# A change to a kernel

A Trainium2 kernel in Tile. Each change is traced through the code before it is run; then its result is given, and at the end why.

## The inputs

From the reference program:

~~~python
D_MODEL = 2048
BATCH = 1
SEQ = 256
DEPTH = 1
CHUNK = 64
EPS = 1e-6
A_HEAD_DIM = 64
A_WIDTH = D_MODEL // 2
A_HEADS = A_WIDTH // A_HEAD_DIM
A_LEFT_CHUNKS = 8
A_BAND = (A_LEFT_CHUNKS + 1) * CHUNK
MAX_REL = 128
N_REL = 2 * MAX_REL + 1
B_WIDTH = D_MODEL - A_WIDTH
B_GROUPS = 8
B_GROUP_DIM = B_WIDTH // B_GROUPS
B_BLOCK = 128
IN_WIDTH = 3 * A_WIDTH + 2 * B_WIDTH
D_FF = 5504
N_MOD = 9
kernel_name = "hybrid_chunk_attn_gmlp_macaron_block"
_first_inputs = setup_inputs
_narrow_inputs = setup_inputs
~~~

The reference program's inputs, by name, type and shape:

~~~text
x: float32 [1, 256, 2048]
c: float32 [1, 2048]
w_ada: float32 [1, 2048, 18432]
b_ada: float32 [1, 18432]
ffn1_pre_g: float32 [1, 2048]
ffn1_post_g: float32 [1, 2048]
ffn1_w_gu: float32 [1, 2048, 11008]
ffn1_w_down: float32 [1, 5504, 2048]
mix_pre_g: float32 [1, 2048]
mix_post_g: float32 [1, 2048]
w_in: float32 [1, 2048, 5120]
rel_bias: float32 [1, 16, 257]
ln_v_g: float32 [1, 1024]
ln_v_b: float32 [1, 1024]
w_s: float32 [1, 8, 128, 128]
b_s: float32 [1, 8, 128]
g_out_a: float32 [1, 1024]
g_out_b: float32 [1, 1024]
w_out: float32 [1, 2048, 2048]
ffn2_pre_g: float32 [1, 2048]
ffn2_post_g: float32 [1, 2048]
ffn2_w_gu: float32 [1, 2048, 11008]
ffn2_w_down: float32 [1, 5504, 2048]
~~~

## The kernel

This version passes the check below. Parts that the changes do not touch are left out, as marked.

~~~python
import math
from contextlib import ExitStack
import numpy as np
import concourse.bass as bass
import concourse.tile as tile
from concourse import mybir
from concourse.masks import make_identity
from concourse._compat import with_exitstack
F32 = mybir.dt.float32
F32R = mybir.dt.float32r
AF = mybir.ActivationFunctionType
ALU = mybir.AluOpType
AX = mybir.AxisListType
P = 128
D = 2048
KT = D // P
S = 256
NT = S // P
FF = 5504
AW = 1024
# ... lines 21 to 23 left out
CH = 512
CHUNKS = [(c, min(CH, FF - c)) for c in range(0, FF, CH)]
# ... lines 26 to 32 left out
SH, SC, GT = (0, 3, 6), (1, 4, 7), (2, 5, 8)
@with_exitstack
def block_kernel(ctx: ExitStack, tc: tile.TileContext, a: dict, out: bass.AP):
    nc = tc.nc
    PSUM = bass.MemoryType.PSUM
    const = ctx.enter_context(tc.tile_pool(name="const", bufs=1))
    yp = ctx.enter_context(tc.tile_pool(name="yp", bufs=1))
    hp = ctx.enter_context(tc.tile_pool(name="hp", bufs=1))
    wraw = ctx.enter_context(tc.tile_pool(name="wraw", bufs=3))
    wsp = ctx.enter_context(tc.tile_pool(name="wsp", bufs=4))
    adap = ctx.enter_context(tc.tile_pool(name="adap", bufs=2))
    sm = ctx.enter_context(tc.tile_pool(name="sm", bufs=4))
    pmm = ctx.enter_context(tc.tile_pool(name="pmm", bufs=6, space=PSUM))
    ptr = ctx.enter_context(tc.tile_pool(name="ptr", bufs=2, space=PSUM))
    uid = [0]
    def nm(s):
        uid[0] += 1
        return f"{s}_{uid[0]}"
    dr = ctx.enter_context(tc.tile_pool(name="dr", bufs=1, space=bass.MemoryType.DRAM))
    x_dram = dr.tile([S, D], F32, tag="x1", name="x1")
    xs = ExitStack()
    xp = xs.enter_context(tc.tile_pool(name="xp1", bufs=1))
    def load_x(xp, src):
        res = [xp.tile([P, D], F32, tag=f"x{t}", name=nm(f"x{t}")) for t in range(NT)]
        for t in range(NT):
# ... lines 58 to 65 stand in the diff
    nc.sync.dma_start(bada, a["b_ada"])
    ident = const.tile([P, P], F32, tag="ident", name="ident")
    make_identity(nc, ident)
    ones = const.tile([P, P], F32, tag="ones", name="ones")
    nc.gpsimd.memset(ones, 1.0)
    mhalf = const.tile([P, 1], F32, tag="mhalf", name="mhalf")
# ... lines 72 to 78 stand in the diff
        nc.tensor.matmul(ps, ah, wl, start=False, stop=False)
        nc.tensor.matmul(ps, al, wh, start=False, stop=stop)
    def load(src, off, n):
# ... lines 82 to 91 stand in the diff
    def rstd(ssq, n, width):
        tot = ssq
        if n > 1:
            tot = sm.tile([P, 1], F32, tag="tot", name=nm("tot"))
            nc.vector.tensor_reduce(tot, ssq, axis=AX.X, op=ALU.add)
        ms = sm.tile([P, 1], F32, tag="ms", name=nm("ms"))
        nc.vector.tensor_scalar(ms, tot, 1.0 / width, EPS, op0=ALU.mult, op1=ALU.add)
        r = sm.tile([P, 1], F32, tag="r", name=nm("r"), bufs=8)
        nc.gpsimd.tensor_tensor(r, ms, mhalf, op=ALU.pow)
        return r
    ada_queue = []
    def ada_block(m, kt):
        st = adap.tile([P, D], F32, tag="ada", name=nm("ada"))
        i = m * KT + kt
        nc.sync.dma_start(st, a["w_ada"][i * P:(i + 1) * P, :])
        nc.vector.tensor_tensor_reduce(
            out=st, in0=st, in1=c_bc, scale=1.0, scalar=bada[:, i:i + 1],
            op0=ALU.mult, op1=ALU.add, accum_out=mod[:, i:i + 1],
        )
    def gain(i, k0, k1):
        nc.vector.scalar_tensor_tensor(
            out=gmul[:, i * KT + k0:i * KT + k1], in0=mod[:, SC[i] * KT + k0:SC[i] * KT + k1],
            scalar=1.0, in1=vec[:, V_PRE[i] + k0:V_PRE[i] + k1], op0=ALU.add, op1=ALU.mult,
        )
    tick_acc = [0.0, 0.0]
    def tick():
        tick_acc[0] += tick_acc[1]
        while tick_acc[0] >= 1.0:
            tick_acc[0] -= 1.0
            if ada_queue:
                ada_block(*ada_queue.pop(0))
    def flush_ada():
        while ada_queue:
            ada_block(*ada_queue.pop(0))
    def gate(i, factor, gp):
        col = sm.tile([P, KT], F32, tag="gcol", name=nm("gcol"), bufs=1)
        nc.vector.scalar_tensor_tensor(
# ... lines 129 to 142 stand in the diff
                hp.tile([P, KT, S], F32R, tag="hlo", name=nm("hlo")))
    def split_act(h32, hi, lo):
        nc.scalar.copy(hi, h32)
        nc.vector.tensor_tensor(lo, h32, hi.bitcast(F32), op=ALU.subtract)
    def pre(i, x, t, ssq, h):
        hi, lo = h
        r = rstd(ssq, 4, D)
# ... lines 150 to 156 stand in the diff
            h32 = sm.tile([P, 4, P], F32, tag="h32", name=nm("h32"), bufs=2)
            for q in range(4):
                kt = 4 * j + q
                g1 = gmul[:, i * KT + kt:i * KT + kt + 1]
                s1 = mod[:, SH[i] * KT + kt:SH[i] * KT + kt + 1]
                if q % 2:
                    nc.scalar.activation(h32[:, q, :], ps[:, q, :], AF.Identity, bias=s1, scale=g1)
# ... lines 164 to 216 stand in the diff
                ah = ap_.tile([P, 4, P], F32R, tag=f"ah{t}", name=nm("ah"), bufs=2)
# ... lines 218 to 231 stand in the diff
                    k1 = min(nk, k0 + 2)
                    wh, wl = split(raw[:, k0 * CH:k1 * CH])
# ... lines 234 to 313 stand in the diff
        gain(0, kt, kt + 1)
        h32 = sm.tile([P, S], F32, tag="h32", name=nm("h32"), bufs=2)
# ... lines 316 to 340 stand in the diff
        ps = [[pmm.tile([P, CH], F32, tag="mm", name=nm("pj")) for _ in range(NT)] for _ in range(2)]
        for kt in range(0, KT, 2):
            raw = load(a["w_in"], win_off[0], 2048)
            win_off[0] += P * 2048
            tick()
            for q in range(2):
                wh, wl = split(raw[:, 1024 * q:1024 * (q + 1)])
                for b in range(2):
                    mv = (wh[:, b * CH:(b + 1) * CH], wl[:, b * CH:(b + 1) * CH])
                    for t in range(NT):
                        ts = slice(t * P, (t + 1) * P)
                        mm3(ps[b][t], (h[0][:, kt + q, ts], h[1][:, kt + q, ts]), mv, kt + q == 0, kt + q == KT - 1)
        return ps
    uv = [yp.tile([P, 2, AW], F32, tag=f"y{t}", name=nm("uv")) for t in range(NT)]
    with tc.tile_pool(name="bp", bufs=1) as bp:
        wst = bp.tile([P, GROUPS, P], F32, tag="wst", name="wst")
        nc.sync.dma_start(wst, a["w_s"])
        nc.gpsimd.memset(wst[64:128, :, 0:64], 0.0)
        lng = bp.tile([P, AW], F32, tag="lng", name="lng")
        nc.sync.dma_start(lng, a["ln_v_g"].partition_broadcast(P))
        lnb = bp.tile([P, AW], F32, tag="lnb", name="lnb")
        nc.sync.dma_start(lnb, a["ln_v_b"].partition_broadcast(P))
        ps = in_pair()
        for t in range(NT):
            v = uv[t][:, 1, :]
            for b in range(2):
                nc.scalar.activation(v[:, b * CH:(b + 1) * CH], ps[b][t], AF.Gelu)
            st = sm.tile([P, 2, 6], F32, tag="bst", name=nm("bst"), bufs=2)
            for b in range(2):
                nc.vector.bn_stats(st[:, b, :], v[:, b * CH:(b + 1) * CH])
            mv = sm.tile([P, 2], F32, tag="bmv", name=nm("bmv"), bufs=2)
            nc.vector.bn_aggr(mv, st)
            ve = sm.tile([P, 1], F32, tag="ms", name=nm("ve"))
            nc.vector.tensor_scalar(ve, mv[:, 1:2], EPS, None, op0=ALU.add)
            r = sm.tile([P, 1], F32, tag="r", name=nm("r"), bufs=8)
            nc.gpsimd.tensor_tensor(r, ve, mhalf, op=ALU.pow)
            nc.vector.tensor_scalar(v, v, mv[:, 0:1], r, op0=ALU.subtract, op1=ALU.mult)
            nc.vector.tensor_tensor(v, v, lng, op=ALU.mult)
            nc.vector.tensor_tensor(v, v, lnb, op=ALU.add)
        ps = in_pair()
        bsq = []
        for t in range(NT):
            u, v = uv[t][:, 0, :], uv[t][:, 1, :]
            for b in range(2):
                nc.scalar.activation(u[:, b * CH:(b + 1) * CH], ps[b][t], AF.Gelu)
            for j in range(2):
                zp = ptr.tile([P, 4, P], F32, tag="tr", name=nm("zp"))
                for q in range(4):
                    gi = 4 * j + q
                    nc.tensor.matmul(zp[:, q, :], wst[:, gi, :], v[:, gi * P:(gi + 1) * P], start=True, stop=True)
                for q in range(4):
                    gi = 4 * j + q
                    us = u[:, gi * P:(gi + 1) * P]
                    nc.vector.scalar_tensor_tensor(out=us, in0=zp[:, q, :], scalar=bt[:, gi:gi + 1], in1=us, op0=ALU.add, op1=ALU.mult)
# ... lines 395 to 400 stand in the diff
            nc.gpsimd.memset(kz[i][64:128, :, 0, :].bitcast(F32), 0.0)
            nc.gpsimd.memset(kz[i][0:64, :, 1, :].bitcast(F32), 0.0)
        oa = [at.tile([P, AW], F32, tag=f"oa{t}", name=f"oa{t}") for t in range(NT)]
        def load_bias(h0):
            bias = at.tile([P, 2, S], F32, tag="bias", name=nm("bias"), bufs=2)
            nc.sync.dma_start(bias, a["rel"][:, h0:h0 + 2, :])
            nc.gpsimd.memset(bias[0:64, :, S - 64:S], MASKED)
            return bias
        def qk_rows(ps, which, t, qt):
            row = at.tile([P, CH], F32, tag="row", name=nm("row"), bufs=2)
            ts = slice(t * P, (t + 1) * P)
            if which == 0:
                nc.scalar.mul(row, ps, 1.0 / math.sqrt(HD))
            else:
                nc.scalar.copy(row, ps)
            tp = ptr.tile([P, 4, P], F32, tag="tr", name=nm("qkt"))
            for q in range(4):
                nc.tensor.transpose(tp[:, q, :], row[:, q * P:(q + 1) * P], ident)
            if which == 0:
                nc.scalar.copy(qt[0][:, :, ts], tp)
                nc.vector.tensor_tensor(qt[1][:, :, ts], tp, qt[0][:, :, ts].bitcast(F32), op=ALU.subtract)
            else:
                for j in range(2):
                    ps_ = slice(64 * j, 64 * j + 64)
                    nc.scalar.copy(kz[0][ps_, :, j, ts], tp[ps_])
                    nc.vector.tensor_tensor(kz[1][ps_, :, j, ts], tp[ps_], kz[0][ps_, :, j, ts].bitcast(F32), op=ALU.subtract)
        def attend(gi, qt, vrow):
            for pr in range(4):
                bias = load_bias(gi * 8 + 2 * pr)
                for t in range(NT):
                    nk = P * (t + 1)
                    ts = slice(t * P, (t + 1) * P)
                    sp = pmm.tile([P, 2, S], F32, tag="mm", name=nm("sp"))
                    mm3(sp[:, :, :nk], (qt[0][:, pr, ts], qt[1][:, pr, ts]),
                        (kz[0][:, pr, :, :nk], kz[1][:, pr, :, :nk]), True, True)
                    sb = at.tile([P, 2, S], F32, tag="sb", name=nm("sb"), bufs=3)
                    mx = sm.tile([P, 2], F32, tag="mx", name=nm("mx"))
                    sumx = sm.tile([P, 2], F32, tag="sumx", name=nm("sumx"))
                    for j in range(2):
                        nc.vector.tensor_tensor_reduce(
                            out=sb[:, j, :nk], in0=sp[:, j, :nk], in1=bias[:, j, S - nk:S],
                            scale=-1.0, scalar=HUGE, op0=ALU.add, op1=ALU.min, accum_out=mx[:, j:j + 1],
                        )
                        nc.scalar.activation(sb[:, j, :nk], sb[:, j, :nk], AF.Exp, bias=mx[:, j:j + 1], scale=-1.0,
                                             accum_out=sumx[:, j:j + 1])
                    rs = sm.tile([P, 2], F32, tag="rs", name=nm("rs"))
                    nc.vector.reciprocal(rs, sumx)
                    pt = ptr.tile([P, 4, P], F32, tag="tr", name=nm("pt"))
                    nb = t + 1
                    for j in range(2):
                        for b in range(nb):
                            nc.tensor.transpose(pt[:, j * nb + b, :], sb[:, j, b * P:(b + 1) * P], ident)
                    pts = at.tile([P, 4, P], F32, tag="pts", name=nm("pts"), bufs=2)
                    nc.scalar.copy(pts[:, :2 * nb, :], pt[:, :2 * nb, :])
                    po = ptr.tile([P, 2, HD], F32, tag="tr", name=nm("po"))
                    for j in range(2):
                        hc = (2 * pr + j) * HD
                        for b in range(nb):
                            nc.tensor.matmul(po[:, j, :], pts[:, j * nb + b, :], vrow[b][:, hc:hc + HD],
                                             start=b == 0, stop=b == nb - 1)
                    for j in range(2):
                        hc = gi * CH + (2 * pr + j) * HD
                        nc.vector.tensor_scalar(oa[t][:, hc:hc + HD], po[:, j, :], rs[:, j:j + 1], None, op0=ALU.mult)
        def new_qt():
            return [at.tile([P, 4, S], F32R, tag=f"qt{i}", name=nm("qt")) for i in range(2)]
        def v_rows(ps):
            res = []
            for t in range(NT):
                vr = at.tile([P, CH], F32, tag=f"vr{t}", name=nm("vr"), bufs=2)
                nc.scalar.copy(vr, ps[t])
                res.append(vr)
            return res
# ... lines 473 to 476 left out
        for t in range(NT):
            qk_rows(pa[1][t], 1, t, None)
        pb = in_pair()
        vr = [v_rows(pb[i]) for i in range(2)]
        attend(0, qt, vr[0])
        pc = in_pair()
        qt = new_qt()
        for t in range(NT):
            qk_rows(pc[0][t], 0, t, qt)
        for t in range(NT):
            qk_rows(pc[1][t], 1, t, None)
        m = new_h()
        def merge(rows, k0, vcol):
            for t in range(NT):
                ts = slice(t * P, (t + 1) * P)
                for j in range(2):
                    tp = ptr.tile([P, 4, P], F32, tag="tr", name=nm("mt"))
                    for q in range(4):
                        nc.tensor.transpose(tp[:, q, :], rows[t][:, (4 * j + q) * P:(4 * j + q + 1) * P], ident)
                    h32 = sm.tile([P, 4, P], F32, tag="h32", name=nm("h32"), bufs=2)
                    nc.vector.tensor_tensor(h32, tp, vec[:, vcol + 4 * j:vcol + 4 * j + 4].unsqueeze(2).to_broadcast([P, 4, P]), op=ALU.mult)
                    ks = slice(k0 + 4 * j, k0 + 4 * j + 4)
                    split_act(h32, m[0][:, ks, ts], m[1][:, ks, ts])
        merge([uv[t][:, 0, :] for t in range(NT)], 8, V_GB)
        rb = [rstd(bsq[t], 1, AW) for t in range(NT)]
# ... lines 502 to 529 stand in the diff
            for j in range(2):
                junk = sm.tile([P, CH], F32, tag="xn", name=nm("junk"), bufs=2)
                nc.scalar.activation(junk, oa[t][:, j * CH:(j + 1) * CH], AF.Square, accum_out=sq[:, j:j + 1])
# ... lines 533 to 579 stand in the diff
def _down(w):
# ... lines 581 to 587 stand in the diff
    return [np.stack([v[k + q, :, c, :] for q in range(2) for c in pr], axis=1)
            for pr in pairs for k in range(ks[0], ks[1], 2)]
def _cols(v):
    return np.asarray(v).reshape(-1, P).T
def kernel(**inputs):
    import concourse.bacc as _bacc
    import concourse.tile as _tile
    from concourse import mybir as _mybir
    from concourse.bass_utils import run_bass_kernel_spmd as _run
    w = {k: np.asarray(v) for k, v in inputs.items()}
    dist = np.clip(P + np.arange(P)[:, None] - np.arange(S)[None, :], -MAX_REL, MAX_REL) + MAX_REL
    arrays = {
        "x": w["x"][0],
        "c": w["c"][0],
        "w_ada": w["w_ada"][0].T,
        "b_ada": _cols(w["b_ada"][0]),
# ... lines 604 to 610 stand in the diff
        "ln_v_g": w["ln_v_g"][0],
# ... lines 612 to 618 stand in the diff
    feeds, args = {}, {}
    for name, v in arrays.items():
        v = np.ascontiguousarray(v)
        feeds[f"in_{name}_dram"] = v
        args[name] = nc.dram_tensor(f"in_{name}_dram", v.shape, _mybir.dt.from_np(v.dtype), kind="ExternalInput").ap()
    out = nc.dram_tensor("out_0_dram", (S, D), _mybir.dt.float32, kind="ExternalOutput").ap()
    with _tile.TileContext(nc) as tc:
        block_kernel(tc, args, out)
    r = _run(nc, [feeds], core_ids=[0])
    return r.results[0]["out_0_dram"].reshape(1, S, D)
~~~

## The check

Each version is built for the chip and then run in the instruction-level simulator with its race detector on. The run must end, and the outputs must be finite and agree with the reference within bounds. A version can fail by a data race, a semaphore race, a deadlock, NaN or inf, wrong values, a read of memory that it has not written, or a refusal by the build. The simulator fills memory that was never written with NaN and refuses most reads of bytes that still belong to an earlier tile. Tile gives a tile its slot at its first write; tiles of one tag take their slots in the order in which the code first writes them, while other ready work may be reordered; a deadlock over slots is found when the kernel is built.

## Change 1, to the kernel above

~~~diff
--- before.py
+++ after.py
@@ -58,8 +58,9 @@
             nc.sync.dma_start(res[t], src[t * P:(t + 1) * P, :])
         return res
     x = load_x(xp, a["x"])
+    c_row = sm.tile([1, D], F32, tag="c_row", name="c_row", bufs=1)
+    nc.sync.dma_start(c_row, a["c"].unsqueeze(0))
     c_bc = const.tile([P, D], F32, tag="c_bc", name="c_bc")
-    nc.sync.dma_start(c_bc, a["c"].partition_broadcast(P))
     vec = const.tile([P, V_N], F32, tag="vec", name="vec")
     nc.sync.dma_start(vec, a["vec"])
     bada = const.tile([P, 9 * KT], F32, tag="bada", name="bada")
@@ -72,7 +73,10 @@
     nc.gpsimd.memset(mhalf, -0.5)
     mod = const.tile([P, 9 * KT], F32, tag="mod", name="mod")
     gmul = const.tile([P, 3 * KT], F32, tag="gmul", name="gmul")
-    nc.scalar.activation(c_bc, c_bc, AF.Silu)
+    for j in range(4):
+        ps = pmm.tile([P, CH], F32, tag="mm", name=nm("cps"))
+        nc.tensor.matmul(ps, ones[0:1, :], c_row[:, j * CH:(j + 1) * CH], start=True, stop=True)
+        nc.scalar.activation(c_bc[:, j * CH:(j + 1) * CH], ps, AF.Silu)
     def mm3(ps, st, mv, start, stop):
         (ah, al), (wh, wl) = st, mv
         nc.tensor.matmul(ps, ah, wh, start=start, stop=False)
@@ -82,10 +86,18 @@
         raw = wraw.tile([P, 2048], F32, tag="raw", name=nm("raw"))
         nc.sync.dma_start(raw[:, :n], src[off:off + P * n].rearrange("(p n) -> p n", p=P))
         return raw
+    slots = {"n": 0, "extra": None}
+    def slot(dt=F32R):
+        pool = wsp
+        if slots["extra"] is not None:
+            if slots["n"] % 7 >= 4:
+                pool = slots["extra"]
+            slots["n"] += 1
+        return (pool.tile([P, 1024], dt, tag="hi", name=nm("hi")),
+                pool.tile([P, 1024], dt, tag="lo", name=nm("lo")))
     def split(raw):
         n = raw.shape[1]
-        hi = wsp.tile([P, 1024], F32R, tag="hi", name=nm("hi"))
-        lo = wsp.tile([P, 1024], F32R, tag="lo", name=nm("lo"))
+        hi, lo = slot()
         nc.scalar.copy(hi[:, :n], raw)
         nc.vector.tensor_tensor(lo[:, :n], raw, hi[:, :n].bitcast(F32), op=ALU.subtract)
         return hi, lo
@@ -129,14 +141,14 @@
             out=col, in0=mod[:, GT[i] * KT:(GT[i] + 1) * KT], scalar=factor,
             in1=vec[:, V_POST[i]:V_POST[i] + KT], op0=ALU.mult, op1=ALU.mult,
         )
+        ps = ptr.tile([KT, P], F32, tag="tr", name=nm("gps"))
+        nc.tensor.transpose(ps, col, ident)
+        row = sm.tile([KT, P], F32, tag="grow", name=nm("grow"), bufs=1)
+        nc.scalar.copy(row, ps)
+        gd = dr.tile([KT, P], F32, tag=f"gd{i}", name=nm("gd"))
+        nc.sync.dma_start(gd, row)
         g = gp.tile([P, D], F32, tag="gate", name=nm("gate"))
-        for j in range(4):
-            dg = sm.tile([P, 4, P], F32, tag="dg", name=nm("dg"), bufs=1)
-            for q in range(4):
-                nc.vector.tensor_scalar(dg[:, q, :], ident, col[:, 4 * j + q:4 * j + q + 1], None, op0=ALU.mult)
-            ps = ptr.tile([P, CH], F32, tag="tr", name=nm("gps"))
-            nc.tensor.matmul(ps, ones, dg.rearrange("p q n -> p (q n)"), start=True, stop=True)
-            nc.scalar.copy(g[:, j * CH:(j + 1) * CH], ps)
+        nc.sync.dma_start(g, gd[:, :].rearrange("k p -> (k p)").partition_broadcast(P))
         return g
     def new_h():
         return (hp.tile([P, KT, S], F32R, tag="hhi", name=nm("hhi")),
@@ -150,7 +162,7 @@
         ts = slice(t * P, (t + 1) * P)
         for j in range(4):
             xn = sm.tile([P, CH], F32, tag="xn", name=nm("xn"), bufs=2)
-            nc.scalar.mul(xn, x[t][:, j * CH:(j + 1) * CH], r)
+            nc.vector.tensor_scalar(xn, x[t][:, j * CH:(j + 1) * CH], r, None, op0=ALU.mult)
             ps = ptr.tile([P, 4, P], F32, tag="tr", name=nm("xtp"))
             for q in range(4):
                 nc.tensor.transpose(ps[:, q, :], xn[:, q * P:(q + 1) * P], ident)
@@ -164,53 +176,79 @@
                 else:
                     nc.vector.tensor_scalar(h32[:, q, :], ps[:, q, :], g1, s1, op0=ALU.mult, op1=ALU.add)
             split_act(h32, hi[:, 4 * j:4 * j + 4, ts], lo[:, 4 * j:4 * j + 4, ts])
-    def post(x, t, y, ysq, g):
-        r = rstd(ysq, 4, D)
+    def y_done(t, n, y, ysq, g):
+        ns = slice(n * CH, (n + 1) * CH)
+        junk = sm.tile([P, CH], F32, tag="xn", name=nm("junk"), bufs=2)
+        nc.scalar.activation(junk, y[t][:, ns], AF.Square, accum_out=ysq[t][:, n:n + 1])
+        nc.vector.tensor_tensor(y[t][:, ns], y[t][:, ns], g[:, ns], op=ALU.mult)
+    def new_ysq():
+        return [sm.tile([P, 4], F32, tag="ysq", name=nm("ysq"), bufs=2) for _ in range(NT)]
+    def post(x, t, y, ysq):
+        r = rstd(ysq[t], 4, D)
         xsq = sm.tile([P, 4], F32, tag="xsq", name=nm("xsq"), bufs=2)
         for j in range(4):
             js = slice(j * CH, (j + 1) * CH)
-            nc.vector.scalar_tensor_tensor(out=y[:, js], in0=y[:, js], scalar=r, in1=g[:, js], op0=ALU.mult, op1=ALU.mult)
-            nc.vector.tensor_tensor(x[t][:, js], x[t][:, js], y[:, js], op=ALU.add)
-            nc.scalar.activation(y[:, js], x[t][:, js], AF.Square, accum_out=xsq[:, j:j + 1])
+            nc.vector.scalar_tensor_tensor(out=x[t][:, js], in0=y[t][:, js], scalar=r, in1=x[t][:, js], op0=ALU.mult, op1=ALU.add)
+            junk = sm.tile([P, CH], F32, tag="xn", name=nm("junk"), bufs=2)
+            nc.scalar.activation(junk, x[t][:, js], AF.Square, accum_out=xsq[:, j:j + 1])
         return xsq
-    def ffn(i, wgu, wdn, h, first, ap_):
+    def ffn(wgu, wdn, h, ap_, plan, rate, gate_of, finish):
         hi, lo = h
-        y = [yp.tile([P, D], F32, tag=f"y{t}", name=nm(f"y{t}")) for t in range(NT)] if not first else None
-        off = [0, 0]
-        state = {}
+        ps_of, acc, act_of, stat = {}, {}, {}, {}
         def hst(kt, t):
             return hi[:, kt, t * P:(t + 1) * P], lo[:, kt, t * P:(t + 1) * P]
-        def start(c):
-            w = CHUNKS[c][1]
-            state[c] = [[pmm.tile([P, CH], F32, tag="mm", name=nm("gu")) for _ in range(NT)] for _ in range(2)]
-        def steps(c, k0, k1):
-            w = CHUNKS[c][1]
-            for kt in range(k0, k1, 2):
-                raw = load(wgu, off[0], 4 * w)
-                off[0] += P * 4 * w
-                tick()
-                for q in range(2):
-                    wh, wl = split(raw[:, 2 * q * w:2 * (q + 1) * w])
-                    for b in range(2):
-                        mv = (wh[:, b * w:(b + 1) * w], wl[:, b * w:(b + 1) * w])
-                        for t in range(NT):
-                            mm3(state[c][b][t][:, :w], hst(kt + q, t), mv, kt + q == 0, kt + q == KT - 1)
+        def banks(n_tr=0):
+            res = [pmm.tile([P, CH], F32, tag="mm", name=nm("gu")) for _ in range(4 - n_tr)]
+            res += [ptr.tile([P, CH], F32, tag="tr", name=nm("gu")) for _ in range(n_tr)]
+            return [[res[2 * b + t] for t in range(NT)] for b in range(2)]
+        def visit(c, p, start, stop, bank_outer=False):
+            off, w = CHUNKS[c]
+            raw = load(wgu, 2 * D * off + p * P * 4 * w, 4 * w)
+            tick()
+            sp = [split(raw[:, 2 * q * w:2 * (q + 1) * w]) for q in range(2)]
+            todo = [(q, b, t) for q in range(2) for b in range(2) for t in range(NT)]
+            if bank_outer:
+                todo.sort(key=lambda v: (v[1], v[2], v[0]))
+            for q, b, t in todo:
+                mv = (sp[q][0][:, b * w:(b + 1) * w], sp[q][1][:, b * w:(b + 1) * w])
+                mm3(ps_of[c][b][t][:, :w], hst(2 * p + q, t), mv, start and q == 0, stop and q == 1)
+        def spill(c):
+            if c not in acc:
+                if c == plan[-1][0]:
+                    tl = yp.tile([P, D], F32, tag="y0", name=nm("acc"))
+                    acc[c] = [[tl[:, (2 * b + t) * CH:(2 * b + t + 1) * CH] for t in range(NT)] for b in range(2)]
+                else:
+                    pr = (slots["hold"].tile([P, 1024], F32, tag="hi", name=nm("acc")),
+                          slots["hold"].tile([P, 1024], F32, tag="lo", name=nm("acc")))
+                    acc[c] = [[pr[b][:, t * CH:(t + 1) * CH] for t in range(NT)] for b in range(2)]
+                for b in range(2):
+                    for t in range(NT):
+                        nc.scalar.copy(acc[c][b][t], ps_of[c][b][t])
+            else:
+                for b in range(2):
+                    for t in range(NT):
+                        nc.vector.tensor_tensor(acc[c][b][t], acc[c][b][t], ps_of[c][b][t], op=ALU.add)
+            del ps_of[c]
         def act(c):
             w = CHUNKS[c][1]
             res = []
             for t in range(NT):
-                g_ps, u_ps = state[c][0][t], state[c][1][t]
-                av = ap_.tile([P, CH], F32, tag="av", name=nm("av"), bufs=4)
-                nc.scalar.activation(av[:, :w], g_ps[:, :w], AF.Silu)
-                nc.vector.tensor_tensor(av[:, :w], av[:, :w], u_ps[:, :w], op=ALU.mult)
+                gu = [ps_of[c][b][t][:, :w] for b in range(2)]
+                if c in acc:
+                    for b in range(2):
+                        nc.vector.tensor_tensor(acc[c][b][t], acc[c][b][t], gu[b], op=ALU.add)
+                    gu = [acc[c][b][t] for b in range(2)]
+                av = ap_.tile([P, CH], F32, tag="av", name=nm("av"), bufs=2)
+                nc.scalar.activation(av[:, :w], gu[0], AF.Silu)
+                nc.vector.tensor_tensor(av[:, :w], av[:, :w], gu[1], op=ALU.mult)
                 res.append(av)
-            state[c] = res
+            act_of[c] = res
+            del ps_of[c]
         def trans(c):
-            w = CHUNKS[c][1]
-            nk = w // P
-            res = []
+            nk = CHUNKS[c][1] // P
+            stat[c] = []
             for t in range(NT):
-                av = state[c][t]
+                av = act_of[c][t]
                 ps = ptr.tile([P, 4, P], F32, tag="tr", name=nm("atp"))
                 for q in range(nk):
                     nc.tensor.transpose(ps[:, q, :], av[:, q * P:(q + 1) * P], ident)
@@ -218,14 +256,16 @@
                 al = ap_.tile([P, 4, P], F32R, tag=f"al{t}", name=nm("al"), bufs=2)
                 nc.scalar.copy(ah[:, :nk, :], ps[:, :nk, :])
                 nc.vector.tensor_tensor(al[:, :nk, :], ps[:, :nk, :], ah[:, :nk, :].bitcast(F32), op=ALU.subtract)
-                res.append((ah, al))
-            state[c] = res
-        def down(c, y, last=False):
-            nk = CHUNKS[c][1] // P
-            ysq = [sm.tile([P, 4], F32, tag="ysq", name=nm("ysq"), bufs=2) for _ in range(NT)] if last else None
+                stat[c].append((ah, al))
+        y = []
+        def down(c):
+            off, w = CHUNKS[c]
+            nk = w // P
+            fresh = not y
+            if fresh:
+                y.extend(yp.tile([P, D], F32, tag=f"y{t}", name=nm(f"y{t}")) for t in range(NT))
             for n in range(4):
-                raw = load(wdn, off[1], nk * CH)
-                off[1] += P * nk * CH
+                raw = load(wdn, D * off + n * P * nk * CH, nk * CH)
                 tick()
                 ps = [pmm.tile([P, CH], F32, tag="mm", name=nm("dn")) for _ in range(NT)]
                 for k0 in range(0, nk, 2):
@@ -234,80 +274,124 @@
                     for t in range(NT):
                         for k in range(k0, k1):
                             s = slice((k - k0) * CH, (k - k0 + 1) * CH)
-                            st = (state[c][t][0][:, k, :], state[c][t][1][:, k, :])
+                            st = (stat[c][t][0][:, k, :], stat[c][t][1][:, k, :])
                             mm3(ps[t], st, (wh[:, s], wl[:, s]), k == 0, k == nk - 1)
                 ns = slice(n * CH, (n + 1) * CH)
                 for t in range(NT):
-                    if c == 0:
+                    if fresh:
                         nc.scalar.copy(y[t][:, ns], ps[t])
                     else:
                         nc.vector.tensor_tensor(y[t][:, ns], y[t][:, ns], ps[t], op=ALU.add)
-                    if last:
-                        junk = sm.tile([P, CH], F32, tag="xn", name=nm("junk"), bufs=2)
-                        nc.scalar.activation(junk, y[t][:, ns], AF.Square, accum_out=ysq[t][:, n:n + 1])
-            return ysq
+        def down_last(c, g):
+            off, w = CHUNKS[c]
+            nk = w // P
+            ysq = new_ysq()
+            blocks = []
+            for i in range(nk):
+                raw = load(wdn, D * off + i * P * 2048, 2048)
+                tick()
+                for q in range(2):
+                    wh, wl = split(raw[:, q * 1024:(q + 1) * 1024])
+                    blocks += [(wh[:, :CH], wl[:, :CH]), (wh[:, CH:], wl[:, CH:])]
+            def mm(t, n):
+                ps = pmm.tile([P, CH], F32, tag="mm", name=nm("dn"))
+                for k in range(nk):
+                    mm3(ps, (stat[c][t][0][:, k, :], stat[c][t][1][:, k, :]), blocks[n * nk + k], k == 0, k == nk - 1)
+                return ps
+            def evac(t, n, ps):
+                ns = slice(n * CH, (n + 1) * CH)
+                nc.vector.tensor_tensor(y[t][:, ns], y[t][:, ns], ps, op=ALU.add)
+                y_done(t, n, y, ysq, g)
+            for n in range(4):
+                evac(0, n, mm(0, n))
+            late = [mm(1, n) for n in range(4)]
+            finish(0, y, ysq)
+            for n in range(4):
+                evac(1, n, late[n])
+            finish(1, y, ysq)
         C = len(CHUNKS)
-        if first:
-            for k in range(KT):
-                first(k)
-                if k == 0:
-                    banks = [pmm.tile([P, CH], F32, tag="mm", name=nm("gu0")) for _ in range(6)]
-                    banks += [ptr.tile([P, CH], F32, tag="tr", name=nm("gu0")) for _ in range(2)]
-                    for c in range(2):
-                        state[c] = [[banks[4 * c + 2 * b + t] for t in range(NT)] for b in range(2)]
-                raw = load(wgu, off[0], 4 * CH)
-                off[0] += P * 4 * CH
-                for c in range(2):
-                    wh, wl = split(raw[:, c * 1024:(c + 1) * 1024])
-                    for b in range(2):
-                        mv = (wh[:, b * CH:(b + 1) * CH], wl[:, b * CH:(b + 1) * CH])
-                        for t in range(NT):
-                            mm3(state[c][b][t], hst(k, t), mv, k == 0, k == KT - 1)
-            y = [yp.tile([P, D], F32, tag=f"y{t}", name=nm(f"y{t}")) for t in range(NT)]
-            act(1)
-            act(0)
-            start(2)
-            steps(2, 0, 4)
-            trans(0)
-            steps(2, 4, 8)
-            trans(1)
-            down(0, y)
-            steps(2, 8, KT)
-            act(2)
-            down(1, y)
-            nxt = 3
+        todo, ready = [], []
+        if plan:
+            kts, credit = 0, 0.0
+            held = plan[0][0]
+            for v, (c, p) in enumerate(plan):
+                while kts < 2 * p + 2:
+                    first(kts)
+                    kts += 1
+                fresh = c not in ps_of
+                if fresh:
+                    for o in [o for o in ps_of if o != held]:
+                        spill(o)
+                    ps_of[c] = banks(0 if c == held else 2)
+                rest = plan[v + 1:]
+                nxt = [d for d, _ in rest if d != held]
+                stop = c not in [d for d, _ in rest] or (c != held and nxt and nxt[0] != c)
+                visit(c, p, fresh, bool(stop), bank_outer=True)
+                credit += 0.4
+                while credit >= 1.0:
+                    credit -= 1.0
+                    if kts < KT:
+                        first(kts)
+                        kts += 1
+                if p == KT // 2 - 1:
+                    if ready:
+                        trans(ready[-1])
+                    act(c)
+                    ready.append(c)
+            for o in list(ps_of):
+                spill(o)
+            todo = [c for c in sorted(acc, reverse=True) if c not in ready]
+            started = todo + ready
+            todo += [c for c in range(C) if c not in started]
         else:
-            start(0)
-            steps(0, 0, KT)
-            act(0)
-            nxt = 1
-        for c in range(nxt, C):
-            start(c)
-            steps(c, 0, KT // 2)
-            trans(c - 1)
-            steps(c, KT // 2, KT)
+            todo = list(range(C))
+        tick_acc[1] = rate
+        for c in todo:
+            if plan and c not in acc and slots["extra"] is None:
+                slots["extra"] = slots["hold"]
+            p0 = max(p for d, p in plan if d == c) + 1 if c in acc else 0
+            pm, pe = (p0 + KT // 2) // 2, KT // 2
+            ps_of[c] = banks()
+            for p in range(p0, pe):
+                if p == pm:
+                    for r in ready:
+                        if r not in stat:
+                            trans(r)
+                visit(c, p, p == p0, p == pe - 1)
             act(c)
-            if c < C - 1:
-                down(c - 1, y)
-        down(C - 2, y)
-        trans(C - 1)
-        return y, down(C - 1, y, last=True)
+            if c == todo[-1]:
+                g = gate_of()
+            for r in ready:
+                down(r)
+            ready = [c]
+        trans(ready[0])
+        down_last(ready[0], g)
     h = new_h()
-    gs = ExitStack()
-    gp = gs.enter_context(tc.tile_pool(name="gp0", bufs=1))
-    xnT = [yp.tile([P, 8, S], F32, tag=f"y{t}", name=nm("xnT")) for t in range(2)]
+    pts = []
     for t in range(NT):
-        xsq = sm.tile([P, 1], F32, tag="xsq0", name=nm("xsq0"), bufs=2)
-        junk = gp.tile([P, D], F32, tag="gate", name=nm("junk"))
-        nc.scalar.activation(junk, x[t], AF.Square, accum_out=xsq)
-        r = rstd(xsq, 1, D)
+        xsq = sm.tile([P, 4], F32, tag="xsq", name=nm("xsq0"), bufs=2)
+        for j in range(4):
+            junk = sm.tile([P, CH], F32, tag="h32", name=nm("junk"), bufs=2)
+            nc.scalar.activation(junk, x[t][:, j * CH:(j + 1) * CH], AF.Square, accum_out=xsq[:, j:j + 1])
+        r = rstd(xsq, 4, D)
         for j in range(4):
             xn = sm.tile([P, CH], F32, tag="xn", name=nm("xn"), bufs=2)
-            nc.scalar.mul(xn, x[t][:, j * CH:(j + 1) * CH], r)
-            ps = ptr.tile([P, 4, P], F32, tag="tr", name=nm("xtp"))
+            nc.vector.tensor_scalar(xn, x[t][:, j * CH:(j + 1) * CH], r, None, op0=ALU.mult)
+            if len(pts) < 6:
+                ps = pmm.tile([P, 4, P], F32, tag="mm", name=nm("xtp"))
+            else:
+                ps = ptr.tile([P, 4, P], F32, tag="tr", name=nm("xtp"))
             for q in range(4):
                 nc.tensor.transpose(ps[:, q, :], xn[:, q * P:(q + 1) * P], ident)
-            nc.scalar.copy(xnT[j // 2][:, 4 * (j % 2):4 * (j % 2) + 4, t * P:(t + 1) * P], ps)
+            pts.append(ps)
+    xnT = [xp.tile([P, 8, S], F32, tag=f"x{i}", name=nm("xnT")) for i in range(2)]
+    for j in range(4):
+        for t in range(NT):
+            dst = xnT[j // 2][:, 4 * (j % 2):4 * (j % 2) + 4, t * P:(t + 1) * P]
+            if t:
+                nc.scalar.copy(dst, pts[4 * t + j])
+            else:
+                nc.vector.tensor_copy(dst, pts[4 * t + j])
     def first(kt):
         ada_block(SC[0], kt)
         ada_block(SH[0], kt)
@@ -316,25 +400,29 @@
         nc.scalar.activation(h32, xnT[kt // 8][:, kt % 8, :], AF.Identity,
                              bias=mod[:, SH[0] * KT + kt:SH[0] * KT + kt + 1], scale=gmul[:, kt:kt + 1])
         split_act(h32, h[0][:, kt, :], h[1][:, kt, :])
-    gs.close()
-    ada_queue += [(GT[0], k) for k in range(KT)]
-    ada_queue += [(m, k) for m in (SC[1], SH[1], SC[2]) for k in range(KT)]
-    tick_acc[1] = 64 / (10 * 12)
-    with tc.tile_pool(name="ap1", bufs=2) as ap_:
-        y, ysq = ffn(0, a["w_gu1"], a["w_dn1"], h, first, ap_)
-    flush_ada()
-    gain(1, 0, KT)
-    gain(2, 0, KT)
-    h = new_h()
-    with tc.tile_pool(name="gp1", bufs=1) as gp:
-        g = gate(0, 0.5, gp)
-        for t in range(NT):
-            xsq = post(x, t, y[t], ysq[t], g)
-            pre(1, x, t, xsq, h)
-            nc.sync.dma_start(x_dram[t * P:(t + 1) * P, :], x[t])
-    xs.close()
-    ada_queue += [(m, k) for m in (GT[1], SH[2]) for k in range(KT)]
-    tick_acc[1] = 0.7
+    PLAN = ([(0, 0), (1, 0), (2, 0), (3, 0), (4, 0)]
+            + [(4, 1), (0, 1), (3, 1), (2, 1), (1, 1)]
+            + [(1, 2), (0, 2), (0, 3), (1, 3), (2, 2), (2, 3), (3, 2), (3, 3), (4, 2), (4, 3)]
+            + [(4, 4), (0, 4), (4, 5), (0, 5), (4, 6), (0, 6), (4, 7), (0, 7)])
+    wx = ExitStack()
+    slots["hold"] = wx.enter_context(tc.tile_pool(name="wx1", bufs=3))
+    h2, x1 = [], []
+    with tc.tile_pool(name="ap1", bufs=2) as ap_, tc.tile_pool(name="gp1", bufs=1) as gp:
+        def gate1():
+            flush_ada()
+            gain(1, 0, KT)
+            x1.extend(load_x(xp, a["x"]))
+            return gate(0, 0.5, gp)
+        def finish1(t, y, ysq):
+            if not h2:
+                h2.extend(new_h())
+            pre(1, x1, t, post(x1, t, y, ysq), h2)
+            nc.sync.dma_start(x_dram[t * P:(t + 1) * P, :], x1[t])
+        ada_queue += [(m, k) for m in (GT[0], SC[1], SH[1]) for k in range(KT)]
+        ffn(a["w_gu1"], a["w_dn1"], h, ap_, PLAN, 0.6, gate1, finish1)
+    h = h2
+    ada_queue += [(m, k) for m in (SC[2], SH[2], GT[1]) for k in range(KT)]
+    tick_acc[1] = 1.0
     bt = vec[:, V_BS:V_BS + GROUPS]
     win_off = [0]
     def in_pair():
@@ -395,6 +483,9 @@
             sq = sm.tile([P, 1], F32, tag="bsq", name=nm("bsq"), bufs=2)
             nc.scalar.activation(v, u, AF.Square, accum_out=sq)
             bsq.append(sq)
+    slots["extra"] = None
+    wx.close()
+    xs.close()
     with tc.tile_pool(name="at", bufs=1) as at:
         kz = [at.tile([P, 4, 2, S], F32R, tag=f"kz{i}", name=f"kz{i}") for i in range(2)]
         for i in range(2):
@@ -502,28 +593,33 @@
         attend(1, qt, vr[1])
         wo_off = [0]
         y = [uv[t].rearrange("p a b -> p (a b)") for t in range(NT)]
-        def out_pair(half, evac):
+        def wo_visit(kt, k0, n_mm):
+            raw = load(a["w_out"], wo_off[0], 2048)
+            wo_off[0] += P * 2048
+            tick()
+            return [split(raw[:, 1024 * q:1024 * (q + 1)]) for q in range(2)]
+        def wo_mm(ps, sp, k0, kt, t):
+            for b in range(2):
+                mv = (sp[0][:, b * CH:(b + 1) * CH], sp[1][:, b * CH:(b + 1) * CH])
+                ts = slice(t * P, (t + 1) * P)
+                mm3(ps[b][t], (m[0][:, k0 + kt, ts], m[1][:, k0 + kt, ts]), mv, kt == 0, kt == 7)
+        def wo_banks():
+            return [[pmm.tile([P, CH], F32, tag="mm", name=nm("wo")) for _ in range(NT)] for _ in range(2)]
+        def out_pair(half, n2):
             k0 = 8 if half == 0 else 0
-            for n2 in range(2):
-                ps = [[pmm.tile([P, CH], F32, tag="mm", name=nm("wo")) for _ in range(NT)] for _ in range(2)]
-                for kt in range(0, 8, 2):
-                    raw = load(a["w_out"], wo_off[0], 2048)
-                    wo_off[0] += P * 2048
-                    tick()
-                    for q in range(2):
-                        wh, wl = split(raw[:, 1024 * q:1024 * (q + 1)])
-                        for b in range(2):
-                            mv = (wh[:, b * CH:(b + 1) * CH], wl[:, b * CH:(b + 1) * CH])
-                            for t in range(NT):
-                                ts = slice(t * P, (t + 1) * P)
-                                kk = k0 + kt + q
-                                mm3(ps[b][t], (m[0][:, kk, ts], m[1][:, kk, ts]), mv, kt + q == 0, kt + q == 7)
-                for t in range(NT):
-                    for b in range(2):
-                        evac(t, 2 * n2 + b, ps[b][t])
-        def evac_b(t, n, ps):
-            nc.scalar.mul(y[t][:, n * CH:(n + 1) * CH], ps, rb[t])
-        out_pair(0, evac_b)
+            ps = wo_banks()
+            for kt in range(0, 8, 2):
+                sp = wo_visit(kt, k0, 2)
+                for q in range(2):
+                    for t in range(NT):
+                        wo_mm(ps, sp[q], k0, kt + q, t)
+            return ps
+        for n2 in range(2):
+            ps = out_pair(0, n2)
+            for t in range(NT):
+                for b in range(2):
+                    n = 2 * n2 + b
+                    nc.scalar.mul(y[t][:, n * CH:(n + 1) * CH], ps[b][t], rb[t])
         asq = []
         for t in range(NT):
             sq = sm.tile([P, 2], F32, tag="asq", name=nm("asq"), bufs=2)
@@ -533,47 +629,57 @@
             asq.append(sq)
         ra = [rstd(asq[t], 2, AW) for t in range(NT)]
         merge(oa, 0, V_GA)
-        ysq = [sm.tile([P, 4], F32, tag="ysq", name=nm("ysq"), bufs=2) for _ in range(NT)]
+    xp = ctx.enter_context(tc.tile_pool(name="xp2", bufs=1))
+    wx2 = ctx.enter_context(tc.tile_pool(name="wx2", bufs=3))
+    x2, h3 = [], []
+    with tc.tile_pool(name="gp2", bufs=1) as gp:
+        ysq = new_ysq()
         def evac_a(t, n, ps):
             ns = slice(n * CH, (n + 1) * CH)
             nc.vector.scalar_tensor_tensor(out=y[t][:, ns], in0=ps, scalar=ra[t], in1=y[t][:, ns], op0=ALU.mult, op1=ALU.add)
-            junk = sm.tile([P, CH], F32, tag="xn", name=nm("junk"), bufs=2)
-            nc.scalar.activation(junk, y[t][:, ns], AF.Square, accum_out=ysq[t][:, n:n + 1])
-        out_pair(1, evac_a)
-    flush_ada()
-    h = new_h()
-    xp = ctx.enter_context(tc.tile_pool(name="xp2", bufs=1))
-    x = load_x(xp, x_dram)
-    with tc.tile_pool(name="gp2", bufs=1) as gp:
+            y_done(t, n, y, ysq, g)
+        flush_ada()
+        gain(2, 0, KT)
         g = gate(1, 1.0, gp)
-        for t in range(NT):
-            xsq = post(x, t, y[t], ysq[t], g)
-            pre(2, x, t, xsq, h)
+        ps = out_pair(1, 0)
+        slots["extra"], slots["n"] = wx2, 0
+        x2.extend(load_x(xp, x_dram))
+        for t in range(NT):
+            for b in range(2):
+                evac_a(t, b, ps[b][t])
+        LAG = 6
+        ps = wo_banks()
+        sp = []
+        for kt in range(8 + LAG):
+            if kt < 8 and kt % 2 == 0:
+                sp += wo_visit(kt, 0, 2)
+            if kt < 8:
+                wo_mm(ps, sp[kt], 0, kt, 0)
+            if kt >= LAG:
+                wo_mm(ps, sp[kt - LAG], 0, kt - LAG, 1)
+        h3.extend(new_h())
+        for t in range(NT):
+            for b in range(2):
+                evac_a(t, 2 + b, ps[b][t])
+            pre(2, x2, t, post(x2, t, y, ysq), h3)
     ada_queue += [(GT[2], k) for k in range(KT)]
-    tick_acc[1] = 0.2
-    with tc.tile_pool(name="ap2", bufs=2) as ap_:
-        y, ysq = ffn(2, a["w_gu2"], a["w_dn2"], h, None, ap_)
-    flush_ada()
-    gp = ctx.enter_context(tc.tile_pool(name="gp3", bufs=1))
-    g = gate(2, 0.5, gp)
-    for t in range(NT):
-        r = rstd(ysq[t], 4, D)
-        for j in range(4):
-            js = slice(j * CH, (j + 1) * CH)
-            nc.vector.scalar_tensor_tensor(out=y[t][:, js], in0=y[t][:, js], scalar=r, in1=g[:, js], op0=ALU.mult, op1=ALU.mult)
-            nc.vector.tensor_tensor(x[t][:, js], x[t][:, js], y[t][:, js], op=ALU.add)
-            nc.sync.dma_start(out[t * P:(t + 1) * P, js], x[t][:, js])
+    with tc.tile_pool(name="ap2", bufs=2) as ap_, tc.tile_pool(name="gp3", bufs=1) as gp:
+        def gate3():
+            flush_ada()
+            return gate(2, 0.5, gp)
+        def finish3(t, y, ysq):
+            r = rstd(ysq[t], 4, D)
+            for j in range(4):
+                js = slice(j * CH, (j + 1) * CH)
+                nc.vector.scalar_tensor_tensor(out=x2[t][:, js], in0=y[t][:, js], scalar=r, in1=x2[t][:, js], op0=ALU.mult, op1=ALU.add)
+                nc.sync.dma_start(out[t * P:(t + 1) * P, js], x2[t][:, js])
+        ffn(a["w_gu2"], a["w_dn2"], h3, ap_, None, 0.15, gate3, finish3)
 def _flat(units):
     return np.concatenate([np.ascontiguousarray(u).reshape(-1) for u in units])
-def _gu(w, paired):
+def _gu(w):
     g, u = w[:, :FF].reshape(KT, P, FF), w[:, FF:].reshape(KT, P, FF)
     units = []
-    rest = CHUNKS
-    if paired:
-        for k in range(KT):
-            units.append(np.stack([g[k, :, 0:CH], u[k, :, 0:CH], g[k, :, CH:2 * CH], u[k, :, CH:2 * CH]], axis=1))
-        rest = CHUNKS[2:]
-    for c, n in rest:
+    for c, n in CHUNKS:
         for k in range(0, KT, 2):
             units.append(np.stack([v[k + q, :, c:c + n] for q in range(2) for v in (g, u)], axis=1))
     return _flat(units)
@@ -581,7 +687,10 @@
     units = []
     for c, n in CHUNKS:
         blk = w[c:c + n].reshape(n // P, P, 4, CH)
-        units += [blk[:, :, j, :].transpose(1, 0, 2) for j in range(4)]
+        if c != CHUNKS[-1][0]:
+            units += [blk[:, :, j, :].transpose(1, 0, 2) for j in range(4)]
+    seq = [blk[k, :, j, :] for j in range(4) for k in range(n // P)]
+    units += [np.stack(seq[i:i + 4], axis=1) for i in range(0, len(seq), 4)]
     return _flat(units)
 def _pairs(w, ks, pairs):
     v = w.reshape(-1, P, w.shape[1] // CH, CH)
@@ -604,7 +713,7 @@
         "vec": np.concatenate([_cols(w[k][0]) for k in (
             "ffn1_pre_g", "mix_pre_g", "ffn2_pre_g", "ffn1_post_g", "mix_post_g", "ffn2_post_g",
             "g_out_a", "g_out_b", "b_s")], axis=1),
-        "w_gu1": _gu(w["ffn1_w_gu"][0], True),
+        "w_gu1": _gu(w["ffn1_w_gu"][0]),
         "w_dn1": _down(w["ffn1_w_down"][0]),
         "w_in": _flat(_pairs(w["w_in"][0], (0, KT), ((8, 9), (6, 7), (0, 2), (4, 5), (1, 3)))),
         "rel": w["rel_bias"][0][:, dist].transpose(1, 0, 2),
@@ -612,7 +721,7 @@
         "ln_v_b": w["ln_v_b"][0],
         "w_s": w["w_s"][0].transpose(2, 0, 1),
         "w_out": _flat(_pairs(w["w_out"][0], (8, 16), ((0, 1), (2, 3))) + _pairs(w["w_out"][0], (0, 8), ((0, 1), (2, 3)))),
-        "w_gu2": _gu(w["ffn2_w_gu"][0], False),
+        "w_gu2": _gu(w["ffn2_w_gu"][0]),
         "w_dn2": _down(w["ffn2_w_down"][0]),
     }
     nc = _bacc.Bacc("TRN2", target_bir_lowering=False, num_devices=1)
~~~

### Trace

1. The diff in order.
 - c load: `c_row` [1, D] in `sm` (bufs=1), then four K=1 matmuls into `pmm` "mm", and Silu from PSUM into `c_bc`.
 - `slot()`: split tiles come from `wsp`, or from `slots["extra"]` for 3 of every 7.
 - `gate`: `col` is transposed into `ptr` [KT, P], copied to `grow`, sent to DRAM tile `gd{i}`, and broadcast back to `g`.
 - `pre`: the scaling moves from ScalarE to VectorE.
 - `y_done`, `new_ysq`, `post`: the gate is applied early, and `post` fuses its add.
 - `ffn`: `banks`, `visit`, `spill`, `act`, `trans`, `down`, `down_last`, driven by `PLAN`.
 - Head: eight transposes are held in 6 "mm" and 2 "tr" banks; `xnT` reuses tags x0/x1.
 - Pools `wx1`, `wx2`, each bufs=3 with tags "hi"/"lo"; `x` is loaded again in `gate1`.
 - `w_out` loops: lagged second half, evacuation through `y_done`.
 - Host packing: `_gu` uniform, `_down` with a different last chunk.

2. c broadcast. `ones[0:1, :]` and `c_row[:, ...]` both start at partition 0, K=1, N=512 fp32, which is one bank. `ones` is memset a few lines above. Each Silu reads its own bank and writes 512 columns; four trips cover 2048. This closes.

3. Gate. `nc.tensor.transpose(ps, col, ident)` turns [128, 16] into [16, 128]; `gd` row k then holds features 128k to 128k+127, and "k p -> (k p)" gives feature order. `gd` is a Tile DRAM tile, so the read is ordered after the write. The tags gd0, gd1, gd2 differ. This closes.

4. Head. Are eight live banks available? `pts` takes 6 "mm" and 2 "tr", exactly bufs 6 and 2. The earlier "mm" users (`cps`) are finished by Silu, which needs nothing from `pts`. `xnT[0]` is first written after all reads of `x[0]` in code order, so its slot frees. `first(kt)` reads `xnT`, and `gate1` reloads x0/x1 only after all 16 `first` calls, since p = 7 forces kts = 16. This closes.

5. Host offsets. `_gu`: chunk c starts at 2·D·off, and visit p advances P·4·w, matching two k-blocks of two w-wide halves on 128 partitions. `_down`: chunk 10 has w = 384, nk = 3, so `seq` has 12 blocks, 3 units of 4; `blocks[n * nk + k]` follows j-major order. Three loads give 6 splits, within the 7 slots that 4 + 3 provide. This closes.

6. PLAN by hand. `held = plan[0][0]` is 0.
 - (0,0): `banks(0)` takes 4 of the 6 "mm".
 - (1,0): fresh; `ps_of` holds only 0, so nothing spills. `banks(2)` takes 2 "mm" and 2 "tr". All eight banks are now in use.
 - (2,0): fresh, so `spill(1)`.
 - (3,0): `spill(2)`.
 - (4,0): `spill(3)`.
 - (4,1) and (0,1): both already in `ps_of`.
 - (3,1): fresh again, so `spill(4)`.

 Stop flags are consistent: for (1,0), `nxt[0]` is 2, so the group closes before its spill.

7. Where do the spills go? The branch is `if c == plan[-1][0]:` with tile "y0", otherwise `slots["hold"].tile(... tag="hi")` and "lo". The last line of the plan is `(4, 6), (0, 6), (4, 7), (0, 7)`, so `plan[-1][0]` is 0. Chunk 0 is the held chunk, excluded by `if o != held`, and `act(0)` deletes its `ps_of` before the closing spill loop. The "y0" branch is therefore never taken.

 Chunks 1, 2, 3 and 4 all take the hold branch: four "hi" and four "lo" tiles from `tc.tile_pool(name="wx1", bufs=3)`.

8. Can the fourth "hi" tile get a slot? Its first write is `nc.scalar.copy(acc[c][b][t], ps_of[c][b][t])` for c = 4, at (3,1). It needs `acc[1]`, `acc[2]` or `acc[3]` to be released. Each is accessed again: (1,2) onward leads to further adds in `spill`, and the last accesses come in `act(c)` during `todo`. After the plan, `ready` is [4, 0] and `todo` begins [3, 2, 1], so all three are alive well past (3,1).

 Could reordering let those accesses run earlier? Visit (3,1) needs 2 "mm" and 2 "tr" banks. Chunk 0 holds 4 "mm" until `act(0)` at (0,7), and chunk 4 holds the other 2 "mm" and both "tr" until `spill(4)` has copied all four out. Every later visit's banks come after these in tag order. So the visits of chunks 3, 2 and 1 wait for `spill(4)`, which waits for an accumulator that only those chunks' later `act` can free. The cycle is closed on every schedule.

9. Is there an escape through `slots["extra"]`? It is None during the plan, so splits do not take hold slots; it also adds no slots. "hi" and "lo" are separate tags with three slots each, so the fourth pair cannot borrow. Had the last entry named chunk 4, the fourth accumulator would have used y0; the printed order names 0.

10. Space while `ap1` and `gp1` are open, in bytes per partition, taking `V_N` as 120 columns from the host concatenation: const 11044, yp 16384, hp 32768, wraw 24576, wsp 32768, adap 16384, sm about 17310, xp 16384, wx1 24576, ap1 20480, gp1 8192. The sum is about 220866. The Trainium skill gives 224 KiB (229376) active and about 208 KiB (212992) after the SWDGE descriptor carveout. The total lies between the two. Every DMA printed is issued from `nc.sync`, and whether this build reserves the carveout is not printed. A refusal for space stays possible and is not settled here.

11. Remaining places. `post` reads y already multiplied by g, and the square in `y_done` is taken before that multiply, so the norm is unchanged. In `down_last`, `late` holds 4 "mm" banks, within 6. In the lagged `w_out` loop, LAG = 6 keeps at most 8 splits requested while 7 slots exist: split kt = 6 and 7 come from the load at kt = 6, and the `wo_mm` for t = 1 at kt = 6 releases index 0. The eighth split waits for that matmul; it needs only splits 0 and earlier banks, so it proceeds. `wx.close()` comes after the B branch, when the extra slots are no longer used.

12. Weighing. The certain fault is the shortage of one accumulator slot at (3,1): four spilled chunks against bufs=3, with the banks needed to free one held behind that same spill. The SBUF total is a lesser, unsettled risk that would show as a build refusal. The forecast is a deadlock over slots, found when the kernel is built.

Verdict before the run: it deadlocks (chance of passing: 4 in 100).

### Result

The version was refused by the build.

~~~text
ValueError: Not enough space for pool "ap1" with 20 kb per partition, max_allocated=0 in MemoryType.SB. There was 19.15625 kb per partition left
  Pool allocated at kernel.py:410
  line 735, in kernel: block_kernel(tc, args, out)
~~~

## Trying a fix

The message says that "ap1" wants 20 KiB per partition while 19.15625 KiB is left. The request is `av` 4 KiB plus `ah0`, `ah1`, `al0`, `al1` 16 KiB. "gp1" then needs 8 KiB for `gate`, so 28672 bytes must fit in 19616: 9056 are missing. The change brought "wx1" with 24576 bytes, `c_row` with 8192 in `sm` although it has one partition, and `grow` with 512. `c_row` and `ones` now serve only the opening broadcast, `row` only one DMA. A repair can share slots whose users come at other times: `ada`, `h32` and `xn` give back 8192 + 512 + 512 = 9216 bytes, without thinning the weight slots. Steps 7 and 8 found the next fault: `plan[-1][0]` is 0, so chunk 4 asks for a fourth "wx1" pair. `plan[-2][0]` names 4, which releases y0 in `act(4)`.

~~~diff
--- before.py
+++ after.py
@@ -59,5 +59,5 @@
         return res
     x = load_x(xp, a["x"])
-    c_row = sm.tile([1, D], F32, tag="c_row", name="c_row", bufs=1)
+    c_row = adap.tile([1, D], F32, tag="ada", name="c_row")
     nc.sync.dma_start(c_row, a["c"].unsqueeze(0))
     c_bc = const.tile([P, D], F32, tag="c_bc", name="c_bc")
@@ -68,5 +68,5 @@
     ident = const.tile([P, P], F32, tag="ident", name="ident")
     make_identity(nc, ident)
-    ones = const.tile([P, P], F32, tag="ones", name="ones")
+    ones = sm.tile([P, P], F32, tag="h32", name="ones", bufs=2)
     nc.gpsimd.memset(ones, 1.0)
     mhalf = const.tile([P, 1], F32, tag="mhalf", name="mhalf")
@@ -144,5 +144,5 @@
         ps = ptr.tile([KT, P], F32, tag="tr", name=nm("gps"))
         nc.tensor.transpose(ps, col, ident)
-        row = sm.tile([KT, P], F32, tag="grow", name=nm("grow"), bufs=1)
+        row = sm.tile([KT, P], F32, tag="xn", name=nm("grow"), bufs=2)
         nc.scalar.copy(row, ps)
         gd = dr.tile([KT, P], F32, tag=f"gd{i}", name=nm("gd"))
@@ -215,5 +215,5 @@
         def spill(c):
             if c not in acc:
-                if c == plan[-1][0]:
+                if c == plan[-2][0]:
                     tl = yp.tile([P, D], F32, tag="y0", name=nm("acc"))
                     acc[c] = [[tl[:, (2 * b + t) * CH:(2 * b + t + 1) * CH] for t in range(NT)] for b in range(2)]
~~~

The savings exceed the 9056 missing bytes by 160, so "ap1" and "gp1" should both fit, and "ap2" with "gp3" has the same total. The shared tags hold short-lived tiles whose readers need no later tile of the tag. Chunks 1, 2 and 3 fill the three hold pairs; chunk 4 uses y0 and leaves it before `down` writes y. Keeping the plan order lets `act(4)` free the "tr" banks before `trans(4)`. The thin margin and an unseen later fault are the risks. Chance of passing: 81 in 100.

The patched version passed the check.

The run confirms that the four edits together pass, though not on a chip; none was tested alone, so the y0 edit is not proven necessary. The patch cures the shortage and keeps every part of the change. It gives up some overlap: `c_row` holds one of the two `ada` slots until the broadcast has read it, and `ones` and `row` share slots with working tiles. The space margin stays thin at 160 bytes.

## Why change 1 failed

A tile pool reserves its bytes for as long as it is open, and a tile of one row costs its full row on every partition, because the allocator reserves those bytes on all 128. Before the change, `c_bc` was loaded straight into its own tile, `gp1` was opened only after `ap1` had closed, and no "wx1" lay under either. After it, `ap1` alone asks for 20480 bytes where 19616 are left, 864 too few.

The second rule concerns the slot fault of steps 7 and 8, which the message does not report: a tag with bufs=3 can hold three live accumulators, and a fourth needs a home whose release does not wait for it.

On a chip. The build refuses this version, so no program exists and nothing reaches a chip.

The trace in hindsight. Step 10 reached the place and left it open. It summed 220866 bytes against about 208 KiB usable, then left it unsettled whether the carveout is reserved, noting that every printed DMA is on `nc.sync`. The Trainium skill's SBUF page gives about 208 KiB usable on trn2 after that reserve. The sum without `ap1` and `gp1` is 192194; with 19616 bytes left, the message implies a limit near 208 KiB, not 224. Tiny tiles, apparently counted unpadded, explain much of the remaining bytes, about 1,200.

Step 12 then ranked the deadlock first. The space error is raised inside the `block_kernel` call, for the pool opened at line 410, before the slot schedule is made. Step 2 checked only the operands of `c_row`; the 17310 bytes that step 10 gives to `sm` do include its full row.

The slot deadlock of steps 7 and 8 holds on the printed lines, but no run showed it, since the first version stopped at the space error. The patched version avoids it by sending chunk 4 to "y0".

To carry over. When a change adds pools or tiles, or keeps more pools open together, near the SBUF limit, sum all pools open together against about 208 KiB per partition on trn2, charging a one-row tile its full row on every partition, and settle that sum before ranking later faults.
